# A change to a kernel

A Trainium2 kernel in Tile. Each change is traced through the code before it is run; then its result is given, and at the end why.

## The inputs

From the reference program:

~~~python
D_MODEL = 2048
BATCH = 1
SEQ = 256
DEPTH = 2
N_A_LAYERS = DEPTH // 2
N_B_LAYERS = DEPTH - N_A_LAYERS
SSM_EXPAND = 2
D_INNER = SSM_EXPAND * D_MODEL
SSM_HEAD_DIM = 64
SSM_HEADS = D_INNER // SSM_HEAD_DIM
SSM_GROUPS = 8
SSM_HEADS_PER_GROUP = SSM_HEADS // SSM_GROUPS
SSM_STATE = 128
CONV_K = 4
SSD_CHUNK = 256
CONV_DIM = D_INNER + 2 * SSM_GROUPS * SSM_STATE
A_IN_DIM = D_INNER + CONV_DIM + SSM_HEADS
GNORM_GROUPS = SSM_GROUPS
ATT_HEADS = 16
ATT_HEAD_DIM = D_MODEL // ATT_HEADS
ATT_WIDTH = ATT_HEADS * ATT_HEAD_DIM
B_IN_DIM = 2 * ATT_WIDTH
KV_DIM = 2 * ATT_WIDTH
MOBA_BLOCK = 256
MOBA_TOPK = 3
Q_CHUNK = 32
ROPE_THETA = 10000.0
EPS = 1e-5
kernel_name = "yoco_mamba2_moba_hybrid"
_drawn_inputs = setup_inputs
def setup_inputs(seed: int = 0) -> dict:
    key = jax.random.key(seed)
    ks = jax.random.split(key, 20)
    f32 = jnp.float32
    def nrm(k, shape, scale):
        return jax.random.normal(k, shape, f32) * scale
    def gain(k, shape):
        return 1.0 + 0.01 * jax.random.normal(k, shape, f32)
    dt = jnp.exp(jax.random.uniform(ks[5], (N_A_LAYERS, SSM_HEADS), f32)
                 * (math.log(0.1) - math.log(0.001)) + math.log(0.001))
    dt_bias = dt + jnp.log(-jnp.expm1(-dt))
    return {
        "x": jax.random.normal(ks[0], (BATCH, SEQ, D_MODEL), f32),
        "a_norm_g": gain(ks[1], (N_A_LAYERS, D_MODEL)),
        "a_w_in": nrm(ks[2], (N_A_LAYERS, D_MODEL, A_IN_DIM), D_MODEL ** -0.5),
        "a_conv_w": nrm(ks[3], (N_A_LAYERS, CONV_K, CONV_DIM), CONV_K ** -0.5),
        "a_conv_b": nrm(ks[4], (N_A_LAYERS, CONV_DIM), 0.01),
        "a_dt_bias": dt_bias,
        "a_A_log": jnp.log(jax.random.uniform(ks[6], (N_A_LAYERS, SSM_HEADS), f32, 1.0, 16.0)),
        "a_D": 1.0 + 0.1 * jax.random.normal(ks[7], (N_A_LAYERS, SSM_HEADS), f32),
        "a_gnorm_g": gain(ks[8], (N_A_LAYERS, D_INNER)),
        "a_w_out": nrm(ks[9], (N_A_LAYERS, D_INNER, D_MODEL), D_INNER ** -0.5),
        "kv_norm_g": gain(ks[10], (D_MODEL,)),
        "w_kv": nrm(ks[11], (D_MODEL, KV_DIM), D_MODEL ** -0.5),
        "b_norm_g": gain(ks[12], (N_B_LAYERS, D_MODEL)),
        "b_w_in": nrm(ks[13], (N_B_LAYERS, D_MODEL, B_IN_DIM), D_MODEL ** -0.5),
        "b_w_out": nrm(ks[14], (N_B_LAYERS, ATT_WIDTH, D_MODEL), ATT_WIDTH ** -0.5),
        "final_norm_g": gain(ks[15], (D_MODEL,)),
    }
def setup_inputs(seed=0):
    import zlib
    import numpy as np
    out = dict(_drawn_inputs(seed))
    spreads = {}
    factors = {'a_norm_g': 5.022,
     'a_conv_b': 5.757,
     'a_gnorm_g': 7.993,
     'kv_norm_g': 8.0,
     'b_norm_g': 8.0,
     'final_norm_g': 166.176,
     'a_D': 12.813}
    for name, (base, spread) in spreads.items():
        noise = np.random.default_rng([zlib.crc32(name.encode()), seed]).standard_normal(out[name].shape)
        drawn = base * np.exp(spread * noise) if base else spread * noise
        out[name] = __import__('jax').numpy.asarray(drawn.astype(out[name].dtype))
    for name, factor in factors.items():
        out[name] = (out[name] * factor).astype(out[name].dtype)
    return out
~~~

## The kernel

This version passes the check below. Parts that the changes do not touch are left out, as marked.

~~~python
import math
from contextlib import ExitStack
import concourse.bass as bass
import concourse.tile as tile
from concourse import mybir
from concourse._compat import with_exitstack
from concourse.masks import make_identity
F32 = mybir.dt.float32
F32R = mybir.dt.float32r
I32 = mybir.dt.int32
AF = mybir.ActivationFunctionType
OP = mybir.AluOpType
P = 128
L = 256
D = 2048
DI = 4096
CONV = 6144
NIN = 10304
G = 8
NH = 16
NEG = -1.0e30
EPS = 1e-5
RAW_BUFS = 4
HI_BUFS = 5
LOOK = 3
MAIN_BANKS = 4
LAG = 1000.0
LAG_END = 0.0
CATCH_UP = 0.3
MARGIN = 750.0
ORDER = "B0 d0 C0 x0 z0 x1 z1 x2 z2 x3 z3 B1 C1 x4 o0 z4 o1 x5 o2 z5 o3 x6 o10 z6 o11 x7 o12 z7 o13 p0 p1 p2 p3".split()
LOAD = 4700.0
WRITE = 5000.0
READ = 7000.0
CROSS = 180.0
class Slots:
    def __init__(self, pool, sizes, banks=None):
        self.pool, self.banks, self.held = pool, banks, {}
        self.shape = {t: shape for t, (shape, _) in sizes.items()}
        self.idle = {t: list(range(n)) for t, (_, n) in sizes.items()}
    def free(self, tag):
        return len(self.idle[tag])
    def make(self, tag, i):
        return self.pool.tile(self.shape[tag], F32, name=tag, tag=f"{tag}{i}", bufs=1)
    def take(self, tag):
        assert self.idle[tag], tag
        i = self.idle[tag].pop(0)
        t = self.make(tag, i)
        self.held[t.tensor.name, t.offset] = tag, i
        if self.banks is not None:
            self.banks.add(t.tensor.name)
        return t
    def give(self, key):
        tag, i = self.held.pop(key)
        self.idle[tag].append(i)
class Parts(Slots):
    def __init__(self, pool, tag, place, shape, n):
        super().__init__(pool, {tag: (shape, n)})
        self.place, self.n, self.tile = place, n, None
    def make(self, tag, i):
        if self.tile is None:
            rows, *cols = self.shape[tag]
            self.tile = self.pool.tile([rows, self.n, *cols], F32, name=tag, tag=self.place)
        return self.tile[:, i]
class Clock:
    def __init__(self):
        self.writes, self.reads, self.last, self.banks = {}, {}, 0.0, set()
    def part(self, a):
        if a.tensor.name in self.banks:
            return a.tensor.name, 0, 0
        row = a.ap[0][0]
        first = a.offset % row if row else a.offset
        return a.tensor.name, first, first + sum(step * (n - 1) for step, n in a.ap[1:])
    def after(self, log, part, engine):
        name, lo, hi = part
        return max([end + (engine.latency if by is engine else CROSS) for x, y, end, by in log.get(name, ())
                    if x <= hi and y >= lo], default=0.0)
    def put(self, log, part, end, engine):
        name, lo, hi = part
        log[name] = [e for e in log.get(name, ()) if e[0] < lo or e[1] > hi][-7:] + [(lo, hi, end, engine)]
class Paced:
    def __init__(self, clock, engine, cost, latency):
        self.clock, self.engine, self.cost, self.latency, self.ns = clock, engine, cost, latency, 0.0
    def __getattr__(self, name):
        call = getattr(self.engine, name)
        def run(out, *args, **kw):
            c = self.clock
            ins = [c.part(a) for a in (*args, *kw.values()) if isinstance(a, bass.AP)]
            to = c.part(out)
            start = max([self.ns, c.after(c.writes, to, self), c.after(c.reads, to, self)]
                        + [c.after(c.writes, i, self) for i in ins])
            self.ns = c.last = start + self.cost(name, out, args, kw)
            c.put(c.writes, to, self.ns, self)
            for i in ins:
                c.put(c.reads, i, self.ns, self)
            return call(out, *args, **kw)
        return run
class Side:
    def __init__(self, clock, engines, lag):
        self.gens, self.clock, self.engines, self.lag = [], clock, engines, lag
    def add(self, gen, ready=None):
        self.gens.append([gen, ready, self.clock.last])
    def advance(self, entry):
        gen, ready, _ = entry
        if ready is not None and not ready():
            return 0
        before = [e.ns for e in self.engines]
        at = 0.0
# ... lines 109 to 116 left out
    def some(self, most):
        PE = self.engines[0]
        for entry in list(self.gens):
            if most <= 0 or any(e.ns > PE.ns + self.lag() for e in self.engines):
                return
            if entry[2] <= PE.ns - MARGIN:
                most -= self.advance(entry)
    def step(self):
        return sum([self.advance(entry) for entry in list(self.gens)])
@with_exitstack
def trunk_kernel(ctx: ExitStack, tc: tile.TileContext, x, a_norm_g, a_w_in, a_conv_w, a_conv_b,
# ... lines 128 to 131 left out
    def is_ap(v):
        return isinstance(v, bass.AP)
    def pe_cost(name, out, args, kw):
        n = math.prod(out.shape[1:])
        if name == "transpose":
            return n / 1.2
        if kw["rhs"].dtype == F32R:
            return n / 2.4 + 13.5
        return 4 * n / 2.4 * (0.56 if out.shape[0] == 64 else 1.02)
    def act_cost(name, out, args, kw):
        fixed = 50.0 if args[0].tensor.name in clock.banks else 93.0
        return math.prod(out.shape[1:]) / 1.2 + fixed + 94.0 * sum(
            is_ap(kw.get(k)) for k in ("scale", "bias", "accum_out"))
    def dve_cost(name, out, args, kw):
        n = max(math.prod(a.shape[1:]) for a in (out, *filter(is_ap, args)))
        scalars = {"tensor_scalar": args[1:3], "scalar_tensor_tensor": args[1:2]}.get(name, ())
        return n / 0.96 + 69.0 + 60.0 * sum(map(is_ap, scalars))
    PE = Paced(clock, nc.tensor, pe_cost, 0.0)
    ACT = Paced(clock, nc.scalar, act_cost, 143.0)
    DVE = Paced(clock, nc.vector, dve_cost, 127.0)
    POOL, SP = nc.gpsimd, nc.sync
    def dram(t, offset, ap):
        return bass.AP(tensor=t.tensor, offset=t.offset + offset, ap=ap)
    const = ctx.enter_context(tc.tile_pool(name="const", bufs=1))
    big = ctx.enter_context(tc.tile_pool(name="big", bufs=1))
    wts = ctx.enter_context(tc.tile_pool(name="wts", bufs=RAW_BUFS))
    hbm = ctx.enter_context(tc.tile_pool(name="hbm", bufs=1, space=bass.MemoryType.DRAM))
    psum = ctx.enter_context(tc.tile_pool(name="psum", bufs=1, space=bass.MemoryType.PSUM))
    scratch = ExitStack()
    work = scratch.enter_context(tc.tile_pool(name="ssd", bufs=2, reuse_waits="tile"))
    S = [Slots(work, {"T": ([P, 512], 2), "u": ([P, 4, L], 1), "xs": ([P, 4, L], 3), "xd": ([P, 2, 512], 1),
                      "cb": ([P, 384], 4), "em": ([P, 2, 384], 2), "z": ([P, 1024], 1), "yt": ([P, 4, L], 2)})]
    banks = Slots(psum, {"s": ([P, 512], 8 - MAIN_BANKS)}, clock.banks)
    spare = Parts(big, "U", "y5", [P, 1024], 2)
    B = {}
    ctx.enter_context(tc.manual_schedule())
    left = [0.0]
    side = Side(clock, [PE, ACT, DVE], lambda: min(LAG, LAG_END + CATCH_UP * (left[0] - PE.ns)))
    def of(tag):
        return next(s for s in (banks, S[0], spare) if tag in s.shape)
    def can(*tags):
        return lambda: all(of(t).free(t) > 0 for t in tags)
    def take(tag):
        return of(tag).take(tag)
    freed = []
    def give(*tiles):
        for t in tiles:
            key = t.tensor.name, t.offset
            freed.append((next(s for s in (banks, S[0], spare) if key in s.held), key, clock.last))
    def settle(until):
        for f in [f for f in freed if f[2] <= until]:
            f[0].give(f[1])
            freed.remove(f)
    def force(until):
        settle(math.inf)
        while not until():
            assert side.step(), "side work waits for itself"
            settle(math.inf)
    def some(most):
        settle(PE.ns - MARGIN)
        side.some(most)
    def copied(t, begin=0.0, issue=700.0):
        copies[0] = max(PE.ns, copies[0], begin) + issue
        clock.put(clock.writes, clock.part(t), copies[0] + READ, POOL)
        return copies[0] + READ
    def make_room(tag):
        force(can(tag))
    blocks = []
    def block(w, ncols, col, ks, operand, form, evac, key):
        blocks.append(dict(w=w, ncols=ncols, col=col, ks=ks, operand=operand, form=form, evac=evac, key=key))
    units = []
    def lay_out():
        for b in blocks:
            ks = b["ks"][::16 if b["form"] == "dt" else 2]
            if b["form"] == "rows":
                units.extend([(b, k, None) for k in ks[:3]] + [(b, k, j) for j in (0, 1) for k in ks[3:]])
            else:
                units.extend((b, k, None) for k in ks)
        def late(first, n, m):
            i = next(i for i, u in enumerate(units) if u[0] is first)
            p, q = units[i:i + n], units[i + n:i + 2 * n]
            units[i:i + 2 * n] = p[:n - m] + q[:n - m] + p[n - m:] + q[n - m:]
        late(blocks[n_out], 8, 2)
        late(blocks[n_fin], 8, 2)
    RAW, HI, LO = {}, {}, {}
    loads, copies, ended = [0.0], [0.0], {}
    def load(u):
        if u >= len(units) or units[u][2] == 1:
            return
        b, k, _ = units[u]
        if b["form"] == "dt":
            t = wts.tile([P, 16, 64], F32, name="raw_dt", tag="raw")
            src = dram(b["w"], b["col"], [[b["ncols"], P], [P * b["ncols"], 16], [1, 64]])
        else:
            t = wts.tile([P, 2, 512], F32, name="raw", tag="raw")
            src = dram(b["w"], k * P * b["ncols"] + b["col"], [[b["ncols"], P], [P * b["ncols"], 2], [1, 512]])
        SP.dma_start(t, src)
        RAW[u] = t
        loads[0] = max(loads[0] + 1200.0, DVE.ns)
        clock.put(clock.writes, clock.part(t), loads[0] + LOAD, SP)
    def split(u):
        b, k, j = units[u]
        if j == 1:
            HI[u], LO[u] = HI.pop(("kept", k)), LO.pop(("kept", k))
            return lambda: None
        t = RAW.pop(u)
        shape = [P, 16, 64] if b["form"] == "dt" else [P, 2, 512]
        hi = wts.tile(shape, F32R, name="hi", tag="hi", bufs=HI_BUFS)
        lo = wts.tile(shape, F32R, name="lo", tag="lo", bufs=HI_BUFS)
        HI[u], LO[u] = hi, lo
        if j == 0:
            HI["kept", k], LO["kept", k] = hi, lo
        ACT.ns = max(ACT.ns, ended.get(u - HI_BUFS, 0.0))
        ACT.activation(hi, t, AF.Copy)
        return lambda: DVE.tensor_sub(lo, t, hi.bitcast(F32))
    accs = {}
    def bank(name):
        t = psum.tile([P, 512], F32, name=name, tag="mm", bufs=MAIN_BANKS)
        clock.banks.add(t.tensor.name)
        return t
    def products(u):
        b, k, row = units[u]
        acc = accs.setdefault(id(b), {})
        hi, lo, k0, k1 = HI.pop(u), LO.pop(u), b["ks"][0], b["ks"][-1]
        last = k + 1 == k1
        if b["form"] == "dt":
            ps = bank("ps_dt")
            for i in range(16):
                for w, n in ((hi, 2 * L), (lo, L)):
                    PE.matmul(ps[0:64, :n], lhsT=w[:, i, :], rhs=b["operand"](i)[:, :n],
                              start=i == 0 and w is hi, stop=i == 15 and w is lo)
            b["evac"](ps[0:64, :])
            some(4)
            return
        rows = (0, 1) if row is None else (row,)
        for j in rows:
            if k == k0:
                acc[j] = bank("ps")
            for i in range(2):
                xo = b["operand"](k + i)
                first, end = k + i == k0, k + i == k1
                xh, xl = xo[:, j * P:(j + 1) * P], xo[:, L + j * P:L + (j + 1) * P]
                PE.matmul(acc[j], lhsT=xh, rhs=hi[:, i, :], start=first, stop=False)
                PE.matmul(acc[j], lhsT=xh, rhs=lo[:, i, :], start=False, stop=False)
                PE.matmul(acc[j], lhsT=xl, rhs=hi[:, i, :], start=False, stop=end)
                if not end:
                    some(2)
            if last:
                b["evac"](acc[j], j)
            if u < 8:
                next(prep, None)
            some(2)
    def halves(ps):
        t = take("T")[:ps.shape[0], :L]
        ACT.activation(t, ps[:, L:2 * L], AF.Copy)
        S[0].give((t.tensor.name, t.offset))
        return ps[:, :L], t
    turned = [0]
    def turn(ps, t):
        if t == 0:
            make_room("U")
            st["U"] = take("U")
            turned[0] += 1
            st["D"] = hbm.tile([L, 512], F32, name="turned", tag=f"D{turned[0] % 2}")
        make_room("T")
        T, U, D = take("T"), st["U"], st["D"]
        DVE.transpose(T.rearrange("p (q j l) -> p q j l", q=4, j=4), ps.rearrange("p (j q l) -> p q j l", q=4, j=4))
        SP.dma_start(D[t * P:(t + 1) * P, :], T)
        written = DVE.ns + WRITE
        freed.append((S[0], (T.tensor.name, T.offset), written))
        if t:
            for q in range(4):
                src = bass.AP(tensor=D.tensor, offset=D.offset + q * P, ap=[[512, 32], [32 * 512, 8], [1, P]])
                POOL.dma_start(U[32 * q:32 * q + 32].rearrange("p (b c) -> p b c", b=8), src)
            return U, copied(U, written, 4 * 600.0)
        return U, None
    def by_channel(U):
        return U.rearrange("p (b j l) -> p j b l", b=8, j=4)
    def in_32s(a):
        return a.rearrange("p j (b l) -> p j b l", l=32)
    ga = const.tile([16, P], F32, name="ga")
    SP.dma_start(ga, dram(a_norm_g, 0, [[P, 16], [1, P]]))
    xl = [big.tile([P, D], F32, name=f"xl{t}", tag=f"y{4 + t}") for t in range(2)]
    xv = x[0].rearrange("(t p) d -> p t d", p=P)
    for h in range(4):
        for t in range(2):
            SP.dma_start(xl[t][:, h * 512:(h + 1) * 512], xv[:, t, h * 512:(h + 1) * 512])
    ident = const.tile([P, P], F32, name="ident")
    make_identity(nc, ident)
    em = take("em")
    vec = em[:112, 1, :P]
    row = 0
    for src, n in ((a_conv_b, 48), (a_gnorm_g, 32), (kv_norm_g, 16), (b_norm_g, 16)):
        POOL.dma_start(vec[row:row + n, :], dram(src, 0, [[P, n], [1, P]]))
        row += n
    cwr = em[:, 0, :256].rearrange("p (a b) -> p a b", a=2)[:96]
    POOL.dma_start(cwr, dram(a_conv_w, 0, [[P, 96], [96 * P, 2], [1, P]]))
    dta = const.tile([64, 2], F32, name="dta")
    POOL.dma_start(dta[:, 0:1], dram(a_dt_bias, 0, [[1, 64], [1, 1]]))
    POOL.dma_start(dta[:, 1:2], dram(a_A_log, 0, [[1, 64], [1, 1]]))
    dr = const.tile([32, 2], F32, name="dr")
    POOL.dma_start(dr, dram(a_D, 0, [[2, 32], [1, 2]]))
    tri = const.tile([P, 384], F32, name="tri", tag="c0")
    POOL.memset(tri, 1.0)
# ... lines 336 to 343 left out
        DVE.tensor_scalar(y.bitcast(I32), v.bitcast(I32), 1, None, op0=OP.logical_shift_right)
# ... lines 345 to 350 left out
        for _ in range(3):
# ... lines 352 to 360 left out
    def root(t, count):
        v, h, y, a = (t[:, i, :] for i in range(4))
        DVE.tensor_scalar(v, v, 1.0 / count, EPS, op0=OP.mult, op1=OP.add)
        ACT.activation(h, v, AF.Sqrt)
        DVE.reciprocal(y, h)
        DVE.tensor_mul(a, y, y)
        DVE.tensor_mul(a, a, v)
        DVE.tensor_scalar(a, a, -0.5, 1.5, op0=OP.mult, op1=OP.add)
        DVE.tensor_mul(y, y, a)
    ones = const.tile([P, 2], F32, name="ones")
    DVE.memset(ones[:, 0:1], 1.0)
    ACT.activation(ones[:, 1:2], ones[:, 0:1], AF.Sqrt)
    g_a = const.tile([P, 16], F32, name="g_a")
    pa = take("s")
    PE.transpose(pa[:, :16], ga, ident[:16, :16])
    ACT.activation(g_a, pa[:, :16], AF.Copy)
    banks.give((pa.tensor.name, pa.offset))
    ss = const.tile([P, 2, 4], F32, name="ss")
    early = big.tile([P, 2, 1024], F32, name="early", tag="y6")
    for h in range(4):
        ACT.activation(early[:, 0, :512], xl[0][:, h * 512:(h + 1) * 512], AF.Square, accum_out=ss[:, 0, h:h + 1])
        v = xl[1][:, h * 512:(h + 1) * 512]
        DVE.scalar_tensor_tensor(early[:, 1, :512], v, 1.0, v, op0=OP.mult, op1=OP.mult, accum_out=ss[:, 1, h:h + 1])
    nt = const.tile([P, 4, 2], F32, name="nt0")
    DVE.tensor_reduce(nt[:, 0, :], ss, axis=mybir.AxisListType.X, op=OP.add)
    r0 = nt[:, 2, :]
    def first_norm():
        root(nt, D)
    gv = const.tile([P, 112], F32, name="gv")
    cbias = const.tile([P, 48], F32, name="cbias")
    g_gn, g_kv, g_b = gv[:, 48:80], gv[:, 80:96], gv[:, 96:112]
    dw = em[:32, 1, P:2 * P].rearrange("p (a b) -> p a b", a=2)
    Dv = const.tile([P, 32], F32, name="Dv")
    cw = const.tile([P, 192], F32, name="cw")
    negA = const.tile([64, 1], F32, name="negA")
    def parameters():
        p = take("s")
        PE.transpose(p[:, 0:32], dw.rearrange("p a b -> p (a b)"), ident[:32, :32])
        PE.transpose(p[:, 128:224], cwr[:, 0, :], ident[:96, :96])
        PE.transpose(p[:, 224:320], cwr[:, 1, :], ident[:96, :96])
        PE.transpose(p[:, 320:432], vec, ident[:112, :112])
        ACT.activation(Dv, p[:, 0:32], AF.Copy)
        ACT.activation(cw, p[:, 128:320], AF.Copy, scale=0.5)
        ACT.activation(gv, p[:, 320:432], AF.Copy)
        give(p, em)
        DVE.tensor_scalar(cbias, gv[:, 0:48], 0.5, None, op0=OP.mult)
        ACT.activation(negA, dta[:, 1:2], AF.Exp)
        DVE.tensor_scalar(negA, negA, -1.0, None, op0=OP.mult)
    def operand(dst, v, gain):
        ACT.activation(dst[:, :L], v, AF.Copy, scale=gain)
        DVE.scalar_tensor_tensor(dst[:, L:], v, gain, dst[:, :L].bitcast(F32), op0=OP.mult, op1=OP.subtract)
    def operands(dst, v, n=L):
        ACT.activation(dst[:, :, :n], v, AF.Copy)
        DVE.tensor_sub(dst[:, :, n:], v, dst[:, :, :n].bitcast(F32))
    hT = big.tile([P, 16, 2 * L], F32R, name="hT", tag="op")
    yn = {}
    st = {}
    def normed(i):
        c = slice(i * 512, (i + 1) * 512)
        DVE.tensor_scalar(xl[0][:, c], xl[0][:, c], r0[:, 0:1], None, op0=OP.mult)
        if i == 0:
            DVE.tensor_scalar(xl[1][:, c], xl[1][:, c], r0[:, 1:2], None, op0=OP.mult)
        else:
            ACT.activation(xl[1][:, c], xl[1][:, c], AF.Copy, scale=r0[:, 1:2])
    def h_gen():
        for k in range(16):
            if k % 4 == 2 and k < 12:
                normed(k // 4 + 1)
            p = take("s")[:, :L]
            for t in range(2):
                PE.transpose(p[:, t * P:(t + 1) * P], xl[t][:, k * P:(k + 1) * P], ident)
            operand(hT[:, k, :], p, g_a[:, k:k + 1])
            st["h", k] = True
            banks.give((p.tensor.name, p.offset))
            yield
    def dt_evac(ps):
        a, t = halves(ps)
        w = big.tile([P, 5, L], F32, name="dtw", tag="y7")
        v = w[0:64, 0, :]
        DVE.scalar_tensor_tensor(v, a, dta[:, 0:1], t, op0=OP.add, op1=OP.add)
        side.add(dt_gen(w))
    def dt_gen(w):
        u, m, e, s, s2 = (w[0:64, i, :] for i in range(5))
        DVE.scalar_tensor_tensor(m, u, -1.0, u, op0=OP.mult, op1=OP.min)
        yield
        ACT.activation(e, m, AF.Exp)
        yield
        DVE.tensor_scalar(m, e, 2.0, None, op0=OP.add)
        DVE.reciprocal(s2, m)
        DVE.tensor_mul(s, e, s2)
        yield
        DVE.tensor_mul(s2, s, s)
        DVE.tensor_scalar(m, s2, 1.0 / 17, None, op0=OP.mult)
        for n in range(7, 0, -1):
            DVE.scalar_tensor_tensor(m, m, 1.0 / (2 * n + 1), s2, op0=OP.add, op1=OP.mult)
            if n % 2:
                yield
        DVE.scalar_tensor_tensor(m, m, 1.0, s, op0=OP.add, op1=OP.mult)
        DVE.tensor_scalar(e, u, 0.0, None, op0=OP.max)
        dt = s2
        DVE.scalar_tensor_tensor(dt, m, 2.0, e, op0=OP.mult, op1=OP.add)
        yield
        a, b = m, e
        DVE.tensor_scalar(b, dt, negA, None, op0=OP.mult)
        POOL.memset(u, 1.0)
        yield
        DVE.tensor_tensor_scan(a, u, b, 0.0, OP.mult, OP.add)
        yield
        AC = hbm.tile([64, L], F32, name="AC")
        POOL.dma_start(AC, a)
        st["AC"] = AC
        b = w[:, 2, :]
        DVE.tensor_copy(b[64:128, :], a)
        DVE.tensor_copy(b[0:64, :], dt)
        yield can("s")
        p = take("s")[:, :L].rearrange("p (t c) -> p t c", t=2)
        for t in range(2):
            PE.transpose(p[:, t, :], b[:, t * P:(t + 1) * P], ident)
        yield
        dal = const.tile([P, 2, P], F32, name="dal", tag="c2")
        ACT.activation(dal, p, AF.Copy)
        give(p)
        st["dal"] = dal
    def conv_gen(U, there, c, key, group=None):
        yield there
        yield can("u", "xs")
        u, v = take("u"), take("xs")
        ACT.activation(in_32s(u), by_channel(U), AF.Copy)
        give(U)
        yield
        for j in range(4):
            k = 3 * 48 + c + j
            ACT.activation(v[:, j, :], u[:, j, :], AF.Identity, bias=cbias[:, c + j:c + j + 1], scale=cw[:, k:k + 1])
        for i in (1, 2, 3):
            yield
            for j in range(4):
                k = (3 - i) * 48 + c + j
                DVE.scalar_tensor_tensor(v[:, j, i:], u[:, j, :L - i], cw[:, k:k + 1], v[:, j, i:],
                                         op0=OP.mult, op1=OP.add)
        yield
        ACT.activation(u, v, AF.Tanh)
        yield
        DVE.scalar_tensor_tensor(v, u, 1.0, v, op0=OP.add, op1=OP.mult)
        give(u)
        st[key] = v
        if group is None:
            return
        yield lambda: "dal" in st and can("xd")()
        xd = take("xd")
        for i in (0, 2):
            yield can("s")
            p = take("s").rearrange("p (t c) -> p t c", t=2)
            for e in range(2):
                for t in range(2):
                    PE.transpose(p[:, t, e * P:(e + 1) * P], v[:, i + e, t * P:(t + 1) * P], ident)
            yield
            h = 2 * (c + i)
            DVE.tensor_mul(xd[:, :, i * P:(i + 2) * P].rearrange("p t (h c) -> p t h c", h=4),
                           p.rearrange("p t (h c) -> p t h c", h=4),
                           st["dal"][:, :, h:h + 4, None].to_broadcast([P, 2, 4, 64]))
            give(p)
        st["xd", group] = xd
    def conv_evac(c, key, group=None):
        def evac(ps, t):
            U, there = turn(ps, t)
            if t:
                side.add(conv_gen(U, there, c, key, group))
        return evac
    def cb_gen(q):
        B, C = st.pop(("B", q)), st.pop(("C", q))
        for j in range(4):
            yield can("s", "cb")
            p, cb = take("s")[:, :384], take("cb")
            PE.matmul(p[:, 0:256], lhsT=B[:, j, 0:P], rhs=C[:, j, :], start=True, stop=True)
            PE.matmul(p[:, 256:384], lhsT=B[:, j, P:L], rhs=C[:, j, P:L], start=True, stop=True)
            yield
            DVE.tensor_mul(cb, p, tri)
            give(p)
            st["cb", 4 * q + j] = cb
        give(B, C)
    def c_evac(q):
        base = conv_evac(40 + 4 * q, ("C", q))
        def evac(ps, t):
            base(ps, t)
            if t:
                side.add(cb_gen(q), lambda: ("B", q) in st and ("C", q) in st)
        return evac
    def pair_gen(g, j):
        c = 4 * g + j
        E = take("em")
        AC = st["AC"]
        R = bass.AP(tensor=AC.tensor, offset=AC.offset + 2 * c * L, ap=[[0, P], [L, 2], [1, L]])
        POOL.dma_start(E[:, :, :L], R)
        yield copied(E)
        yield lambda: "dal" in st
        dal = st["dal"]
        for h in range(2):
            a = 64 + 2 * c + h
            ACT.activation(E[:, h, 256:384], E[:, h, P:L], AF.Relu, bias=dal[:, 1, a:a + 1], scale=-1.0)
            ACT.activation(E[:, h, 0:256], E[:, h, 0:256], AF.Relu, bias=dal[:, 0, a:a + 1], scale=-1.0)
        ACT.activation(E, E, AF.Exp, scale=-1.0)
        yield lambda: ("cb", g) in st
        DVE.tensor_mul(E, E, st["cb", g][:, None, :].to_broadcast([P, 2, 384]))
        yield lambda: ("xd", g) in st and can("s")() and (("y", g) in st or can("yt")())
        xd, xs = st["xd", g], st["xs", g]
        q = take("s")[:, :L]
        for h in range(2):
            PE.matmul(q[h * 64:(h + 1) * 64, :], lhsT=xd[:, 0, j * P + h * 64:j * P + (h + 1) * 64],
                      rhs=E[:, h, 0:256], start=True, stop=False)
        for h in range(2):
            PE.matmul(q[h * 64:(h + 1) * 64, P:L], lhsT=xd[:, 1, j * P + h * 64:j * P + (h + 1) * 64],
                      rhs=E[:, h, 256:384], start=False, stop=True)
        give(E)
        if ("y", g) not in st:
            st["y", g], st["n", g] = take("yt"), 0
        yield
# ... lines 577 to 580 left out
        if st["x", g] == 4:
            give(xs, xd, st["cb", g])
        yield lambda: ("z", g) in st
        z = st["z", g]
        y = y.rearrange("p (b l) -> p b l", l=32)
        DVE.scalar_tensor_tensor(y, y, 0.5, by_channel(z)[:, j], op0=OP.mult, op1=OP.mult)
        st["n", g] += 1
        if st["n", g] == 4 and g not in (1, 3):
            give(z)
    def norm_gen(g):
        y = st.pop(("y", g))
        if g > 4:
            yield lambda: ("done", "o13" if g == 7 else "o3") in st
        s = big.tile([P, 4, L], F32, name="squares", tag=f"y{g % 5}")
        ACT.activation(s, y, AF.Square)
# ... lines 596 to 600 left out
        for t in range(2):
            PE.transpose(p[:, t, :], s[:, 0, t * P:(t + 1) * P], ident)
        yield
        v = const.tile([P, 4, 2], F32, name=f"nt{g % 2}")
        DVE.tensor_reduce(v[:, 0, :], p, axis=mybir.AxisListType.X, op=OP.add)
        give(p)
        yield
# ... lines 608 to 610 left out
        R = take("s")[:, :L]
        for t in range(2):
            PE.transpose(R[:, t * P:(t + 1) * P], r[:, t:t + 1].to_broadcast([P, P]), ident)
        yield
        for j in range(4):
# ... lines 616 to 618 left out
        yn[g] = big.tile([P, 4, 2 * L], F32R, name=f"yn{g}", tag=f"y{g % 5}")
# ... lines 620 to 622 left out
        for j in range(4):
            st["yn", 4 * g + j] = True
    def z_gen(U, there, g):
        yield there
        if g in (1, 3):
            yield lambda: g == 1 or st.get(("n", 1)) == 4
            z = big.tile([P, 1024], F32, name=f"z{g}", tag="y6")
        else:
            yield can("z")
            z = take("z")
        ACT.activation(z, U, AF.Tanh, scale=0.5)
        yield
        DVE.scalar_tensor_tensor(z, z, 1.0, U, op0=OP.add, op1=OP.mult)
        give(U)
        st["z", g] = z
    def z_evac(g):
        def evac(ps, t):
            U, there = turn(ps, t)
            if t:
                side.add(z_gen(U, there, g))
        return evac
    def x_evac(g):
        base = conv_evac(4 * g, ("xs", g), g)
        def evac(ps, t):
            base(ps, t)
            if not t:
                return
            for j in range(4):
                side.add(pair_gen(g, j), lambda: "AC" in st and can("em")())
            side.add(norm_gen(g), lambda: st.get(("n", g)) == 4)
        return evac
    def h_op(k):
        return hT[:, k, :]
    def open_b():
        force(lambda: not side.gens)
        scratch.close()
        p = scratch.enter_context(tc.tile_pool(name="att", bufs=2, reuse_waits="tile"))
# ... lines 660 to 662 left out
        B["x1T"] = [p.tile([P, 8, L], F32, name=f"x1T{i}", tag=f"V{i}", bufs=1) for i in range(2)]
        cs = p.tile([P, 2, L], F32, name="cs", bufs=1)
        POOL.dma_start(cs, rope_cs)
        B["cs"] = cs
        negm = const.tile([P, L], F32, name="negm", tag="c1")
# ... lines 668 to 671 left out
    def x1_load():
        B["x1"] = [big.tile([P, D], F32, name=f"x1{t}", tag=f"y{7 - t}") for t in range(2)]
        for t in range(2):
            POOL.dma_start(B["x1"][t], xv[:, t])
        copies[0] = max(PE.ns, copies[0]) + 1200.0
        yield copies[0] + READ
        st["x1"] = True
    def x1_gen(n):
        p, x1 = B["p"], B["x1"]
        for k in range(4 * n, 4 * n + 4):
            yield can("s")
            q = take("s")[:, :L]
            for t in range(2):
                PE.transpose(q[:, t * P:(t + 1) * P], x1[t][:, k * P:(k + 1) * P], ident)
            if k < 4 * n + 2:
                t = k - 4 * n
                yield can("T")
                s = take("T")
                ACT.activation(s, x1[t][:, n * 512:(n + 1) * 512], AF.Square, accum_out=ss[:, t, n:n + 1])
                give(s)
                st["squares", n, t] = True
            yield
            operand(B["kvop"][:, k, :], q, g_kv[:, k:k + 1])
            st["kv", k] = True
            ACT.activation(B["x1T"][k // 8][:, k % 8, :], q, AF.Copy)
            give(q)
    def out_evac(n, last):
        def evac(ps, t):
            if "x1" not in st:
                force(lambda: "x1" in st)
            v = B["x1"][t][:, n * 512:(n + 1) * 512]
            DVE.tensor_add(v, ps, v)
            if t == 0 or not last:
                return
            if n == 0:
                B["kvop"] = big.tile([P, 16, 2 * L], F32R, name="kvop", tag="op")
            side.add(x1_gen(n))
            if n == 3:
                side.add(r1_gen())
                B["K"] = [big.tile([P, 8, L], F32, name=f"K{i}", tag=f"y{4 + i}") for i in range(2)]
        return evac
    def r1_gen():
        yield lambda: all(("squares", n, t) in st for n in range(4) for t in range(2))
        p = B["p"]
        r1 = p.tile([P, 4, 2], F32, name="r1", bufs=1)
        DVE.tensor_reduce(r1[:, 0, :], ss, axis=mybir.AxisListType.X, op=OP.add)
        yield
        yield from rsqrt(r1, D)
        r1 = r1[:, 2, :]
        r1h = p.tile([P, 2], F32, name="r1h", bufs=1)
        DVE.tensor_scalar(r1h, r1, 0.5, None, op0=OP.mult)
        B["r1h"] = r1h
        yield can("s")
        R = take("s")[:, :L]
        for t in range(2):
            PE.transpose(R[:, t * P:(t + 1) * P], r1[:, t:t + 1].to_broadcast([P, P]), ident)
        yield
        rB = const.tile([P, L], F32, name="rB", tag="c0")
        ACT.activation(rB, R, AF.Copy)
        give(R)
        yield
        csr = const.tile([P, 2, L], F32, name="csr", tag="c2")
        DVE.tensor_mul(csr, B["cs"], rB[:, None, :].to_broadcast([P, 2, L]))
        B["csr"] = csr
        bop = [big.tile([P, 4, 2 * L], F32R, name=f"bop{i}", tag=f"y{i}") for i in range(4)]
# ... lines 737 to 745 left out
        B["V"] = [p.tile([P, 2, 1024], F32, name=f"V{i}", tag=f"V{i}", bufs=1) for i in range(2)]
# ... lines 747 to 763 left out
    def rope(dst, u, cs):
        tmp = take("T")
        t, dst = in_32s(tmp.rearrange("p (h l) -> p h l", h=2)), in_32s(dst)
        cos, sin = (in_32s(cs[:, i:i + 1, :]).to_broadcast([P, 2, 8, 32]) for i in range(2))
        DVE.tensor_mul(t[0:64], u[64:128], sin[64:128])
        DVE.tensor_mul(t[64:128], u[0:64], sin[0:64])
        DVE.tensor_mul(dst, u, cos)
        DVE.tensor_add(dst, dst, t)
        give(tmp)
    class Half:
        def __init__(self, U, i, left):
            self.U, self.heads, self.left = U, by_channel(U)[:, 2 * i:2 * i + 2], left
        def read(self):
            self.left[0] -= 1
            if not self.left[0]:
                give(self.U)
    def two(U):
        left = [2]
        return [Half(U, i, left) for i in range(2)]
    def k_evac(n):
        def gen(half, there, h):
            yield there
            yield can("T")
            rope(B["K"][h // 8][:, h % 8:h % 8 + 2, :], half.heads, B["csr"])
            half.read()
            st["k", h] = True
        def evac(ps, t):
            U, there = turn(ps, t)
            if t:
                for i, half in enumerate(two(U)):
                    side.add(gen(half, there, 4 * n + 2 * i), lambda: "csr" in B)
        return evac
    def v_evac(n):
        def evac(ps, t):
            ACT.activation(B["V"][n // 2][:, t, n % 2 * 512:(n % 2 + 1) * 512], ps, AF.Copy,
                           scale=B["r1h"][:, t:t + 1])
            if n == 3 and t:
                B["oop"] = big.tile([P, 16, 2 * L], F32R, name="oop", tag="op")
        return evac
    scale = float(P) ** -0.5
    def att_gen(half, there, h0):
# ... lines 805 to 841 left out
        W = take("PT")
        for e in range(2):
            yield can("s")
            T = take("s")[:, :384]
            for i in range(3):
                PE.transpose(T[:, i * P:(i + 1) * P], E[:, e, i * P:(i + 1) * P], ident)
            yield
            ACT.activation(W[:, e, :], T, AF.Copy)
            give(T)
        give(E, m)
        yield can("s")
        o = take("s").rearrange("p (e l) -> p e l", e=2)
        for e in range(2):
            PE.matmul(o[:, e, :], lhsT=Vh[e][:, 0, :], rhs=W[:, e, 0:256], start=True, stop=False)
            PE.matmul(o[:, e, P:L], lhsT=Vh[e][:, 1, :], rhs=W[:, e, 256:384], start=False, stop=True)
        give(W)
        yield
        if ("z", h0) not in st:
            yield can("q")
            z = take("q")
            ACT.activation(z, o, AF.Copy)
            give(o)
            o = z
            yield lambda: ("z", h0) in st
        gate = st.pop(("z", h0))
        DVE.tensor_mul(gate.heads, in_32s(o), gate.heads)
# ... lines 868 to 870 left out
        gate.read()
        st["op", h0] = st["op", h0 + 1] = True
    def q_evac(n):
        def evac(ps, t):
            U, there = turn(ps, t)
            if t:
                for i, half in enumerate(two(U)):
                    side.add(att_gen(half, there, 4 * n + 2 * i))
        return evac
    def gate_gen(U, there, n):
        yield there
        for c in (slice(0, 512), slice(512, 1024)):
            yield can("T")
            th = take("T")
            ACT.activation(th, U[:, c], AF.Tanh, scale=0.5)
            yield
            DVE.scalar_tensor_tensor(U[:, c], th, 1.0, U[:, c], op0=OP.add, op1=OP.mult)
            give(th)
        for i, half in enumerate(two(U)):
            st["z", 4 * n + 2 * i] = half
    def zb_evac(n):
        def evac(ps, t):
            U, there = turn(ps, t)
            if t:
                side.add(gate_gen(U, there, n))
        return evac
    def b_op(k):
        return B["bop"][k // 4][:, k % 4, :]
    for n in range(4):
        block(w_kv, 2 * D, 512 * n, range(16), lambda k: B["kvop"][:, k, :], "x", k_evac(n), "kv")
    for n in range(4):
        block(w_kv, 2 * D, D + 512 * n, range(16), lambda k: B["kvop"][:, k, :], "x", v_evac(n), "kv")
    for kind, n in ("z0", "q0", "z1", "q1", "z2", "q2", "q3", "z3"):
        n = int(n)
        if kind == "q":
            block(b_w_in, 2 * D, 512 * n, range(16), b_op, "x", q_evac(n), "b")
        else:
            block(b_w_in, 2 * D, D + 512 * n, range(16), b_op, "x", zb_evac(n), "b")
    def fin_add(n, t, ps):
        v = B["x1"][t][:, n * 512:(n + 1) * 512]
        DVE.tensor_add(v, ps, v)
        make_room("T")
        s = take("T")
        ACT.activation(s, v, AF.Square, accum_out=ss[:, t, n:n + 1])
        give(s)
        return v
    def fin_evac(n):
        def evac(ps, t):
            if n == 1 and t == 0:
                ACT.activation(ones[:, 1:2], ones[:, 0:1], AF.Sqrt)
            if n == 0 and t == 0:
                B["gf"] = big.tile([P, D], F32, name="gf", tag="y0")
                POOL.dma_start(B["gf"], dram(final_norm_g, 0, [[0, P], [1, D]]))
            v = fin_add(n, t, ps)
            DVE.tensor_mul(v, v, B["gf"][:, n * 512:(n + 1) * 512])
        return evac
    def fin_part():
        p = B["p"].tile([P, 2], F32, name="part", bufs=1)
        DVE.tensor_reduce(p, ss[:, :, 0:3], axis=mybir.AxisListType.X, op=OP.add)
        B["part"] = p
    def last_evac(ps, t):
# ... lines 932 to 934 left out
        w = B["p"].tile([P, 4, 1], F32, name="sfin", bufs=2)
        DVE.tensor_add(w[:, 0, :], ss[:, t, 3:4], B["part"][:, t:t + 1])
        root(w, D)
        r = w[:, 2, :]
        o = B["x1"][t]
        for c in (0, 512):
            ACT.activation(o[:, c:c + 512], o[:, c:c + 512], AF.Copy, scale=r)
        DVE.tensor_scalar(o[:, 1024:1536], o[:, 1024:1536], r, None, op0=OP.mult)
        DVE.scalar_tensor_tensor(v, v, r, gf[:, 1536:], op0=OP.mult, op1=OP.mult)
        for c in (1024, 0, 1536, 512):
            SP.dma_start(dram(out, t * P * D + c, [[D, P], [1, 512]]), o[:, c:c + 512])
    n_fin = len(blocks)
    for n in range(4):
        block(b_w_out, D, 512 * n, range(16), lambda k: B["oop"][:, k, :], "rows" if n == 3 else "x",
              last_evac if n == 3 else fin_evac(n), "op")
    names = {id(blocks[i]): name for i, name in names.items()}
    lay_out()
    first_p = next(i for i, u in enumerate(units) if u[0] is blocks[n_out])
    for u in range(RAW_BUFS):
        load(u)
    warm = take("s")
    for h in range(4):
        PE.matmul(warm, lhsT=ident, rhs=xl[1][:, h * 512:(h + 1) * 512], start=True, stop=True)
    for i in range(2):
        PE.matmul(warm, lhsT=ident, rhs=RAW[0][:, i, :], start=True, stop=True)
    banks.give((warm.tensor.name, warm.offset))
    prep = h_gen()
    rest_of_first = split(0)
    load(RAW_BUFS)
    first_norm()
    normed(0)
    rest_of_first()
    for _ in range(3):
        next(prep)
    begun = 1
    for u in range(len(units)):
        while begun <= min(u + (1 if u < 7 else u - 5 if u < 7 + LOOK else LOOK), len(units) - 1):
            split(begun)()
            load(begun + RAW_BUFS)
            begun += 1
        if u == 2:
            DVE.tensor_copy(dw, dr[:, :, None].to_broadcast([32, 2, 64]))
        if u == 7:
            parameters()
        b, k, _ = units[u]
        need = b["key"], k + (15 if b["form"] == "dt" else 1)
        if need not in st:
            force(lambda: need in st)
        if u == first_p + 12:
            open_b()
        rest = (b["ks"][-1] + 1 - k) * (0.32e3 if b["form"] == "dt" else 1.36e3) * (0.5 if b["form"] == "rows" else 1.0)
        left[0] = PE.ns + rest
        products(u)
        ended[u] = PE.ns
        if k + 2 > b["ks"][-1]:
            st["done", names.get(id(b))] = True
    scratch.close()
_INS = ['x', 'a_norm_g', 'a_w_in', 'a_conv_w', 'a_conv_b', 'a_dt_bias', 'a_A_log', 'a_D', 'a_gnorm_g', 'a_w_out',
        'kv_norm_g', 'w_kv', 'b_norm_g', 'b_w_in', 'b_w_out', 'final_norm_g']
_OUTS = [((1, 256, 2048), 'float32')]
def _rope_table():
    import numpy as _np
    f = _np.float32
    inv = f(10000.0) ** (-_np.arange(0, 128, 2, dtype=f) / f(128))
    ang = _np.arange(256, dtype=f)[:, None] * inv[None, :]
    cos, sin = _np.cos(ang).T, _np.sin(ang).T
    return _np.ascontiguousarray(_np.stack([_np.concatenate([cos, cos]), _np.concatenate([sin, -sin])], axis=1),
                                 dtype=f)
def kernel(**inputs):
    import numpy as _np
    import concourse.bacc as _bacc
    import concourse.tile as _tile
    from concourse import mybir as _mybir
    from concourse.bass_utils import run_bass_kernel_spmd as _run
    nc = _bacc.Bacc("TRN2", target_bir_lowering=False, num_devices=1)
    arrays, args = {}, []
    named = [(name, _np.ascontiguousarray(inputs[name])) for name in _INS] + [("rope_cs", _rope_table())]
    for name, a in named:
        arrays[f"in_{name}_dram"] = a
        args.append(nc.dram_tensor(f"in_{name}_dram", a.shape, _mybir.dt.from_np(a.dtype), kind="ExternalInput").ap())
    for i, (shape, dtype) in enumerate(_OUTS):
        dt = _mybir.dt.from_np(_np.dtype(dtype))
        args.append(nc.dram_tensor(f"out_{i}_dram", shape, dt, kind="ExternalOutput").ap())
# ... lines 1018 to 1023 left out
~~~

## The check

Each version is built for the chip and then run in the instruction-level simulator with its race detector on. The run must end, and the outputs must be finite and agree with the reference within bounds. A version can fail by a data race, a semaphore race, a deadlock, NaN or inf, wrong values, a read of memory that it has not written, or a refusal by the build. The simulator fills memory that was never written with NaN and refuses most reads of bytes that still belong to an earlier tile. Tile gives a tile its slot at its first write; tiles of one tag take their slots in the order in which the code first writes them, while other ready work may be reordered; a deadlock over slots is found when the kernel is built.

## Change 1, to the kernel above

~~~diff
--- before.py
+++ after.py
@@ -225,7 +225,11 @@
         else:
             t = wts.tile([P, 2, 512], F32, name="raw", tag="raw")
             src = dram(b["w"], k * P * b["ncols"] + b["col"], [[b["ncols"], P], [P * b["ncols"], 2], [1, 512]])
-        SP.dma_start(t, src)
+        if u:
+            SP.dma_start(t, src)
+        else:
+            for i in range(2):
+                SP.dma_start(t[:, i, :], dram(b["w"], i * P * b["ncols"] + b["col"], [[b["ncols"], P], [1, 512]]))
         RAW[u] = t
         loads[0] = max(loads[0] + 1200.0, DVE.ns)
         clock.put(clock.writes, clock.part(t), loads[0] + LOAD, SP)
@@ -242,6 +246,11 @@
         if j == 0:
             HI["kept", k], LO["kept", k] = hi, lo
         ACT.ns = max(ACT.ns, ended.get(u - HI_BUFS, 0.0))
+        if not u:
+            for i in range(2):
+                ACT.activation(hi[:, i, :], t[:, i, :], AF.Copy)
+                DVE.tensor_sub(lo[:, i, :], t[:, i, :], hi[:, i, :].bitcast(F32))
+            return lambda: None
         ACT.activation(hi, t, AF.Copy)
         return lambda: DVE.tensor_sub(lo, t, hi.bitcast(F32))
     accs = {}
@@ -272,8 +281,8 @@
                 first, end = k + i == k0, k + i == k1
                 xh, xl = xo[:, j * P:(j + 1) * P], xo[:, L + j * P:L + (j + 1) * P]
                 PE.matmul(acc[j], lhsT=xh, rhs=hi[:, i, :], start=first, stop=False)
-                PE.matmul(acc[j], lhsT=xh, rhs=lo[:, i, :], start=False, stop=False)
-                PE.matmul(acc[j], lhsT=xl, rhs=hi[:, i, :], start=False, stop=end)
+                PE.matmul(acc[j], lhsT=xl, rhs=hi[:, i, :], start=False, stop=False)
+                PE.matmul(acc[j], lhsT=xh, rhs=lo[:, i, :], start=False, stop=end)
                 if not end:
                     some(2)
             if last:
@@ -287,7 +296,9 @@
         S[0].give((t.tensor.name, t.offset))
         return ps[:, :L], t
     turned = [0]
-    def turn(ps, t):
+    def turn(ps, t, rows=None):
+        if rows is not None:
+            ACT.activation(ps, ps, AF.Copy, scale=rows[:, t:t + 1])
         if t == 0:
             make_room("U")
             st["U"] = take("U")
@@ -313,9 +324,10 @@
     SP.dma_start(ga, dram(a_norm_g, 0, [[P, 16], [1, P]]))
     xl = [big.tile([P, D], F32, name=f"xl{t}", tag=f"y{4 + t}") for t in range(2)]
     xv = x[0].rearrange("(t p) d -> p t d", p=P)
-    for h in range(4):
+    def load_x(h):
         for t in range(2):
             SP.dma_start(xl[t][:, h * 512:(h + 1) * 512], xv[:, t, h * 512:(h + 1) * 512])
+    load_x(0)
     ident = const.tile([P, P], F32, name="ident")
     make_identity(nc, ident)
     em = take("em")
@@ -370,21 +382,29 @@
     ones = const.tile([P, 2], F32, name="ones")
     DVE.memset(ones[:, 0:1], 1.0)
     ACT.activation(ones[:, 1:2], ones[:, 0:1], AF.Sqrt)
+    ss = const.tile([P, 2, 4], F32, name="ss")
+    early = big.tile([P, 2, 1024], F32, name="early", tag="y6")
+    DVE.memset(early[:, 0, 512:], 1.0)
+    warm = take("s")
+    def warm_up(n):
+        for _ in range(n):
+            PE.matmul(warm, lhsT=early[:, 0, 512:512 + P], rhs=early[:, 0, 512:], start=True, stop=True)
+    warm_up(1)
     g_a = const.tile([P, 16], F32, name="g_a")
     pa = take("s")
     PE.transpose(pa[:, :16], ga, ident[:16, :16])
     ACT.activation(g_a, pa[:, :16], AF.Copy)
     banks.give((pa.tensor.name, pa.offset))
-    ss = const.tile([P, 2, 4], F32, name="ss")
-    early = big.tile([P, 2, 1024], F32, name="early", tag="y6")
-    for h in range(4):
+    warm_up(2)
+    banks.give((warm.tensor.name, warm.offset))
+    nt = const.tile([P, 4, 2], F32, name="r0")
+    r0 = nt[:, 2, :]
+    def squares(h):
         ACT.activation(early[:, 0, :512], xl[0][:, h * 512:(h + 1) * 512], AF.Square, accum_out=ss[:, 0, h:h + 1])
         v = xl[1][:, h * 512:(h + 1) * 512]
         DVE.scalar_tensor_tensor(early[:, 1, :512], v, 1.0, v, op0=OP.mult, op1=OP.mult, accum_out=ss[:, 1, h:h + 1])
-    nt = const.tile([P, 4, 2], F32, name="nt0")
-    DVE.tensor_reduce(nt[:, 0, :], ss, axis=mybir.AxisListType.X, op=OP.add)
-    r0 = nt[:, 2, :]
     def first_norm():
+        DVE.tensor_reduce(nt[:, 0, :], ss, axis=mybir.AxisListType.X, op=OP.add)
         root(nt, D)
     gv = const.tile([P, 112], F32, name="gv")
     cbias = const.tile([P, 48], F32, name="cbias")
@@ -415,17 +435,8 @@
     hT = big.tile([P, 16, 2 * L], F32R, name="hT", tag="op")
     yn = {}
     st = {}
-    def normed(i):
-        c = slice(i * 512, (i + 1) * 512)
-        DVE.tensor_scalar(xl[0][:, c], xl[0][:, c], r0[:, 0:1], None, op0=OP.mult)
-        if i == 0:
-            DVE.tensor_scalar(xl[1][:, c], xl[1][:, c], r0[:, 1:2], None, op0=OP.mult)
-        else:
-            ACT.activation(xl[1][:, c], xl[1][:, c], AF.Copy, scale=r0[:, 1:2])
     def h_gen():
         for k in range(16):
-            if k % 4 == 2 and k < 12:
-                normed(k // 4 + 1)
             p = take("s")[:, :L]
             for t in range(2):
                 PE.transpose(p[:, t * P:(t + 1) * P], xl[t][:, k * P:(k + 1) * P], ident)
@@ -437,7 +448,14 @@
         a, t = halves(ps)
         w = big.tile([P, 5, L], F32, name="dtw", tag="y7")
         v = w[0:64, 0, :]
-        DVE.scalar_tensor_tensor(v, a, dta[:, 0:1], t, op0=OP.add, op1=OP.add)
+        DVE.tensor_add(v, a, t)
+        make_room("s")
+        p = take("s")[:, :L]
+        for i in range(2):
+            PE.transpose(p[:, i * P:(i + 1) * P], r0[:, i:i + 1].to_broadcast([P, P]), ident)
+        DVE.tensor_mul(v, v, p[0:64])
+        give(p)
+        DVE.tensor_scalar(v, v, dta[:, 0:1], None, op0=OP.add)
         side.add(dt_gen(w))
     def dt_gen(w):
         u, m, e, s, s2 = (w[0:64, i, :] for i in range(5))
@@ -522,7 +540,7 @@
         st["xd", group] = xd
     def conv_evac(c, key, group=None):
         def evac(ps, t):
-            U, there = turn(ps, t)
+            U, there = turn(ps, t, r0)
             if t:
                 side.add(conv_gen(U, there, c, key, group))
         return evac
@@ -637,7 +655,7 @@
         st["z", g] = z
     def z_evac(g):
         def evac(ps, t):
-            U, there = turn(ps, t)
+            U, there = turn(ps, t, r0)
             if t:
                 side.add(z_gen(U, there, g))
         return evac
@@ -950,28 +968,27 @@
     names = {id(blocks[i]): name for i, name in names.items()}
     lay_out()
     first_p = next(i for i, u in enumerate(units) if u[0] is blocks[n_out])
-    for u in range(RAW_BUFS):
-        load(u)
-    warm = take("s")
-    for h in range(4):
-        PE.matmul(warm, lhsT=ident, rhs=xl[1][:, h * 512:(h + 1) * 512], start=True, stop=True)
-    for i in range(2):
-        PE.matmul(warm, lhsT=ident, rhs=RAW[0][:, i, :], start=True, stop=True)
-    banks.give((warm.tensor.name, warm.offset))
     prep = h_gen()
-    rest_of_first = split(0)
-    load(RAW_BUFS)
-    first_norm()
-    normed(0)
-    rest_of_first()
+    for h in range(1, 3):
+        load(2 * h - 2)
+        load(2 * h - 1)
+        load_x(h)
     for _ in range(3):
         next(prep)
+    split(0)
+    load(4)
     begun = 1
     for u in range(len(units)):
         while begun <= min(u + (1 if u < 7 else u - 5 if u < 7 + LOOK else LOOK), len(units) - 1):
             split(begun)()
             load(begun + RAW_BUFS)
+            if begun == 1:
+                load_x(3)
             begun += 1
+        if u in (1, 3, 5, 6):
+            squares(u // 2)
+        if u == 7:
+            first_norm()
         if u == 2:
             DVE.tensor_copy(dw, dr[:, :, None].to_broadcast([32, 2, 64]))
         if u == 7:
~~~

### Trace

**Step 1. Hunks in order.**
1. `load`: unit 0 fills its `raw` tile with two DMAs, `t[:, 0, :]` and `t[:, 1, :]`.
2. `split`: unit 0 makes hi/lo by halves and returns an empty lambda.
3. `products`: the `xl`·hi and `xh`·lo products trade places; `stop=end` is now on lo.
4. `turn`: optional `rows`; ACT scales the PSUM accumulator in place.
5. `load_x(h)`: only chunk 0 of x is loaded early.
6. Warm-up on `early[:, 0, 512:]` into an `s` bank; `squares(h)` becomes a function; tile `nt` is renamed from "nt0" to "r0"; the reduce moves into `first_norm`.
7. `normed` is removed, so hT holds unnormalised x times the gain.
8. `dt_evac`: multiplies by a transposed r0 from a new `s` bank, then adds the bias.
9. `conv_evac` and `z_evac` pass r0.
10. Main: new load order, `load_x(3)` after split(1), `squares` at u = 1, 3, 5, 6, `first_norm` at u = 7.

**Step 2. Does the split load of unit 0 bring the same bytes?** The old source has strides `[ncols,P],[P*ncols,2],[1,512]` from `k*P*ncols + col`. Unit 0 is block B0 with k = 0, so half i starts at `i*P*ncols + col`, which is the offset used. Each destination is [128, 512]. B0 is not "dt" (its evac comes through `conv_evac`, and "dt" is d0), so `t` is the [P, 2, 512] tile. Both halves are written.

**Step 3. The halves of hi and lo.** `hi[:, i, :]` is written by ACT, then `lo[:, i, :]` by DVE from `t` and hi; Tile adds the cross-engine wait. Together they cover i = 0, 1. `j` is None for this unit, so the "kept" branch is not entered. `RAW.pop(0)` follows `load(0)`.

**Step 4. Accumulation flags.** For k = 0, i = 0: `xh`·hi has start=True, the other two False. For the final pair `end` is true at i = 1 and sits on the third matmul, which is last in issue order. The sum has the same three terms. The PSUM page of the Trainium skill says the first matmul of a group must clear the bits; it still does.

**Step 5. Is the warm-up reading written bytes?** `DVE.memset(early[:, 0, 512:], 1.0)` writes 512 columns. `lhsT=early[:, 0, 512:512 + P]` and `rhs=early[:, 0, 512:]` lie inside them. `squares` writes `early[:, 0, :512]` and `early[:, 1, :512]`, disjoint from these. The output is one [128, 512] fp32 bank. Bank slots: idle [0,1,2,3]; warm takes 0, pa takes 1; pa is returned giving [2,3,1], then warm giving [2,3,1,0]. No double give: each key leaves `held` once. `early` is tag y6 as before, and its next holder (z1) comes well after u = 6.

**Step 6. Does every x chunk arrive before its transposes?** One `next(prep)` does one k. Three calls up front do k = 0, 1, 2, in chunk 0 (k 0..3). In `products`, for u < 8, each of the two rows calls `next`: u=0 does 3, 4; u=1 does 5, 6; u=2: 7, 8; u=3: 9, 10; u=4: 11, 12; u=5: 13, 14; u=6: 15. Needs: unit u requires ("h", 2u+1): u=0 needs 1, u=3 needs 7 (done at u=2), u=7 needs 15 (done at u=6). No `force` is reached. Chunk 3 is first read for k = 12 during u = 4; `load_x(3)` is issued in the while loop at u = 0, when `begun == 1`. Chunks 1 and 2 are loaded before the first `next`. The writer precedes the reader in the code every time, so Tile orders them.

**Step 7. Can the SP queue block itself?** SP order: ga, x0, raw0, raw1, x1, raw2, raw3, x2, raw4, raw5, x3. `raw` has 4 slots; raw4 waits for split(0), whose ACT and DVE reads need raw0 only. raw5 waits for split(1), needing raw1. split(0) is written after the first three `next(prep)`, which need ga, ident and x0. PE, ACT and DVE work ahead of split(1) asks for nothing behind raw5 in SP: unit 0's products need only k = 0, 1, and are written later anyway. Chunk 3 readers come later still. There is no cycle.

**Step 8. Is r0 complete, and does it survive?** `squares(u // 2)` gives 0, 1, 2, 3 for u = 1, 3, 5, 6, so all eight `ss` columns are written before `first_norm` at u = 7. B0 has 8 units (k pairs 0..14), so its evac runs in `products(7)`, after `first_norm`. In `root`, y is index 2, matching `r0 = nt[:, 2, :]`. Could a later tile take r0's slot, now that r0 is read through z7? `norm_gen` makes const tiles named "nt0" and "nt1"; the new name "r0" keeps it apart from those, and no printed tile carries that name. The part of `norm_gen` left out is not guessed at. The growth is 32 bytes per partition.

**Step 9. Slots of xl.** xl[1] is on y5, which `spare` also uses as "U". The U tile is created in `turn` at u = 7, t = 0. The last reads of xl[1] are k = 15 and `squares(3)`, both at u = 6. There is no read after the reuse.

**Step 10. Scaling in `turn`.** `ACT.activation(ps, ps, AF.Copy, scale=rows[:, t:t+1])`: ps is [128 tokens, 512 channels] fp32; row t holds tokens t·128 onward; r0[:, t] is those tokens' factor. ScalarE may read and write PSUM with a 4-byte dtype by the skill's PSUM page. DVE's transpose then reads the bank, a RAW that Tile covers. Is another group open in that bank? `acc[j]` has its own "mm" bank, and its last matmul has been issued. Copy ignores stale bits, and the next tenant opens with start=True.

**Step 11. Algebra.** (r·x·g)·W = r·(x·g·W) per token. All consumers: B, C, x go through `conv_evac` (`c_evac` and `x_evac` call it as base), z through `z_evac`, dt separately. The scale precedes the conv and bias. The k, q and zb evacuations call `turn(ps, t)` with None and have their own norms. No segment is missed or scaled twice.

**Step 12. dt.** `v = a + t` has one PSUM input. Then `p` from transposing `r0[:, i:i+1].to_broadcast([P, P])` has every row equal to r0's column; p[:, i·128+b] = r of token i·128+b. `v` is [64 channels, 256 tokens], so `v*p[0:64]` is right, with one PSUM input and start partition 0 on both. The bias is added last, as it should be. Is `t` safe across `make_room("s")` after its early give? Its reader `tensor_add` is written before. At u = 8 the side generator of B0's conv has no group and takes no `s`, so a bank is free after `settle`.

**Step 13. Removed names.** `normed` and `rest_of_first` have no printed uses left. The removed warm-up's `ident` and RAW reads carried no needed ordering. `advance` is partly left out, so side pacing under the changed clock cannot be traced in full; `make_room` and `force` still govern slots.

**Step 14. Weighing.** No step found a fault. The riskiest new access is the late r0 read in `turn`, closed by `first_norm()` at `u == 7` and the tile name "r0". The remaining risk is a shifted side schedule reaching an assertion. The forecast is that the version passes.

Verdict before the run: it passes the check (chance of passing: 90 in 100).

### Result

The version passed the check.

## Why change 1 passed

A near version deadlocked:

~~~text
DeadlockException: Deadlock detected!
Tile nt0_1707 (needed by I-1708, InstTensorReduce from kernel.py::96) is waiting for a slot of tag 'nt0' (without tag= or offset=, a tile's tag is its name) of pool 'const' (bufs=1); all of that tag's slots are held by nt0_114.
Tile raw_1731 (needed by I-1732, InstDMACopy from kernel.py::229) is waiting for a slot of tag 'raw' (without tag= or offset=, a tile's tag is its name) of pool 'wts' (bufs=4); all of that tag's slots are held by raw_1617, raw_1648, raw_1670, raw_1702.
Tile em_1794 (needed by I-1795, InstDMACopy from kernel.py::571) is waiting for a slot of tag 'em1' of pool 'ssd' (bufs=1); all of that tag's slots are held by em_1567.
[cut]
~~~

From that version to this one:

~~~diff
--- before.py
+++ after.py
@@ -398,5 +398,5 @@
     warm_up(2)
     banks.give((warm.tensor.name, warm.offset))
-    nt = const.tile([P, 4, 2], F32, name="nt0")
+    nt = const.tile([P, 4, 2], F32, name="r0")
     r0 = nt[:, 2, :]
     def squares(h):
~~~

The easiest break was the lifetime of the first norm's tile. Previously `normed` was the printed reader of `r0`, so "nt0" was free before `norm_gen(0)` asked for `name=f"nt{g % 2}"`. Now `turn(ps, t, r0)` reads it in every conv and z evacuation through z7, far after group 0's norm is written. The line that keeps this right is `nt = const.tile([P, 4, 2], F32, name="r0")`.

The near version differs only in that name. With "nt0", both tiles use one tag in `const` (bufs=1). The message says `nt0_1707`, needed by the `InstTensorReduce` I-1708, waits for the slot held by `nt0_114`. That reduce is very likely `norm_gen`'s `DVE.tensor_reduce(v[:, 0, :], ...)`. The slot frees only after the last `r0` read, which the code writes later and which depends on work behind the reduce: a cycle, if `tc.manual_schedule()` keeps each engine in the order of the code, as its name suggests.

The waits for `raw_1731` and `em_1794` are likely consequences: a stalled DVE issues no further `tensor_sub(lo, ...)`, so raw slots stay held. The message gives the shared tag, its single slot and the holder; that the slot frees only after the holder's last access is how Tile releases a tile. The build ends there, so no program reaches a chip.

The trace in hindsight. The forecast was right. Step 8 decided it: it saw that `r0` is now read through z7, that `norm_gen` makes "nt0" and "nt1", and that the name "r0" separates them. It asked whether a later tile could take the slot and did not name the form of the failure; the near run shows the later tile waits instead, and the build deadlocks.

Recounted: the prep order in step 6, the squares at u = 1, 3, 5, 6, and the bank list [2,3,1,0].

Steps 8 and 13 touched left-out lines of `norm_gen` and `advance` and said so. The pass settles, for the build and simulator, step 13's doubt about side pacing and step 14's about an assertion.

To carry over. When a change lets a long-lived tile be read much later than before, compare its tag (its name by default) with every tile of that pool made in between. With bufs=1, a shared tag makes the later tile's first write wait for the earlier tile's last access, which may itself stand behind that write.
